# A change to a kernel

A Trainium2 kernel in raw Bass. Each change is traced through the code before it is run; then its result is given, and at the end why.

## The inputs

From the reference program:

~~~python
D_MODEL = 1024
BATCH = 1
SEQ = 256
DEPTH = 2
CHUNK = 64
Q_BLOCK = 128
N_A_LAYERS = DEPTH // 2
N_B_LAYERS = DEPTH - N_A_LAYERS
DIFF_HEADS = 8
DIFF_HEAD_DIM = D_MODEL // (2 * DIFF_HEADS)
DIFF_V_DIM = 2 * DIFF_HEAD_DIM
SB_HEADS = 16
SB_HEAD_DIM = D_MODEL // SB_HEADS
PEER_HEADS = 8
PEER_N_KEYS = 128
PEER_N_EXPERTS = PEER_N_KEYS * PEER_N_KEYS
PEER_TOPK = 16
PEER_QUERY_DIM = 128
PEER_HALF = PEER_QUERY_DIM // 2
PEER_TOKEN_BLOCK = 128
ROPE_THETA = 10000.0
LN_EPS = 1e-5
RMS_EPS = 1e-5
DEEPNORM_ALPHA = (2.0 * DEPTH) ** 0.25
DEEPNORM_BETA = (8.0 * DEPTH) ** -0.25
DEPTH_2 = 4
N_MIXERS = 3
D_FF = 4 * D_MODEL
RMS_EPS_2 = 1e-6
N_BUCKETS = 32
MAX_DISTANCE = 128
N_BIAS_HEADS = 16
A_HEADS = 16
A_HEAD_DIM = 64
IDX_HEADS = 8
IDX_DIM = 64
TOPK_MAX = 256
A_IN = A_HEADS * A_HEAD_DIM + 2 * A_HEAD_DIM + IDX_HEADS * IDX_DIM + IDX_DIM + IDX_HEADS
B_HEADS = 16
B_KV_HEADS = 4
B_HEAD_DIM = 64
WINDOW = 128
B_IN = (B_HEADS + 2 * B_KV_HEADS) * B_HEAD_DIM
def setup_inputs(seed=0):
    out = dict(first_inputs(seed))
    for name, value in second_inputs(seed + 1).items():
        if name != "x":
            out[name + "_2"] = value
    return out
def setup_inputs(seed=0):
    import zlib
    import numpy as np
    out = dict(_drawn_inputs(seed))
    spreads = {}
    factors = {'a_q_gain_2': 8.0,
     'a_k_gain_2': 8.0,
     'b_q_gain_2': 8.0,
     'b_k_gain_2': 8.0,
     'c_q_a_gain_2': 8.0,
     'c_kv_a_gain_2': 8.0,
     'c_q_gain_2': 8.0,
     'c_k_gain_2': 8.0}
    for name, (base, spread) in spreads.items():
        noise = np.random.default_rng([zlib.crc32(name.encode()), seed]).standard_normal(out[name].shape)
        drawn = base * np.exp(spread * noise) if base else spread * noise
        out[name] = __import__('jax').numpy.asarray(drawn.astype(out[name].dtype))
    for name, factor in factors.items():
        out[name] = (out[name] * factor).astype(out[name].dtype)
    return out
~~~

## The kernel

This version passes the check below. Parts that the changes do not touch are left out, as marked.

~~~python
import math
from contextlib import ExitStack
import numpy as np
import concourse.bass as bass
from concourse import mybir
F32 = mybir.dt.float32
U32 = mybir.dt.uint32
I32 = mybir.dt.int32
ALU = mybir.AluOpType
ACT = mybir.ActivationFunctionType
AX = mybir.AxisListType
P = 128
T = 256
NT = T // P
D = 1024
KB = D // P
BANK = 512
SLOTS = 4
SLOT_COLS = 512
FF = 4 * D
FB = FF // P
HD = 64
HEADS = 16
DIFF_V = 128
PEER_HEADS, PEER_KEYS, TOPK, SEL = 8, 128, 16, 128
IDX_HEADS, K_SEL = 8, 64
KV_HEADS = 4
Q_RANK, KV_RANK, NOPE, ROPE, QK = 256, 128, 64, 32, 96
WINDOW = 128
N_BUCKETS, MAX_DISTANCE = 32, 128
A_IN = HEADS * HD + 2 * HD + IDX_HEADS * HD + HD + IDX_HEADS
B_IN = (HEADS + 2 * KV_HEADS) * HD
C_IN = Q_RANK + KV_RANK + ROPE
ALPHA = 4.0 ** 0.25
LAMBDA_INIT = 0.8 - 0.6 * math.exp(-0.3 * 0)
LN_EPS = 1e-5
RMS_EPS = 1e-5
RMS_EPS_2 = 1e-6
GAIN_ROWS = 2 * 4 * KB + Q_RANK // P + KV_RANK // P
MASKED = -1e30
TAKEN = -3e38
# ... lines 42 to 44 left out
ROUNDER = 1.5 * 2 ** 23
PI_BELOW = 3.1415925
CONSTS_LOADED = 16 * 11
GATHER_SLOTS = 8
GATHER_HALF = GATHER_SLOTS // 2
INDEX_SETS = 4
GATHERS_A_PASS = INDEX_SETS * GATHER_HALF
CONST_COLS = {}
_at = 0
for _name, _width in (("identity", P), ("flip", P), ("chunk_mask", NT * T), ("causal_mask", NT * T),
                      ("window_mask", T), ("stick_mask", 384), ("later", P), ("ones", P),
# ... lines 56 to 59 left out
CONST_WIDTH = _at
SMALL_COLS = {}
# ... lines 62 to 66 left out
SMALL_WIDTH = _at
def constants():
    c = np.zeros((P, CONST_WIDTH), np.float32)
    def put(name, value):
        at, width = CONST_COLS[name]
        c[:value.shape[0], at:at + width] = value.reshape(value.shape[0], width)
# ... lines 73 to 103 left out
    def __init__(self, sem):
        self.sem, self.total = sem, 0
    def plan(self, n=1):
        before = self.total
        self.total += n
        return before
class Group:
    def __init__(self, bank, filled, freed):
        self.bank, self.filled, self.freed, self.free = bank, filled, freed, freed - 1
class Chunk:
    pass
def build(nc, A, out):
    es = ExitStack()
    with es:
        def sb(name, shape, dt=F32):
            return es.enter_context(nc.sbuf_tensor(name, shape, dt))
        def sem(name):
            return es.enter_context(nc.semaphore(name))
# ... lines 122 to 125 left out
        heads_arena = sb("heads_arena", [P, FB * T])
# ... lines 127 to 130 left out
        gathered = arena[:, :].rearrange("p (s d) -> p s d", d=D)
# ... lines 132 to 138 left out
        scratch = sb("scratch", [P, 12 * T])
# ... lines 140 to 149 left out
        rstd = sb("rstd", [P, 64])
        sums = sb("sums", [P, 64])
# ... lines 152 to 161 left out
        scores = y[:, :, 0:2048]
        cand = y[:, 0, 2048:3072], y[:, 1, 2048:3072]
        peer_k = heads_arena[:, HEADS * T:2 * HEADS * T]
        match = peer_k[:, 0:2048]
        p_at = [2048]
        def peer_tile(width, dt=F32):
            a = peer_k[:, p_at[0]:p_at[0] + width]
            p_at[0] += width
            return a if dt == F32 else a.bitcast(dt)
        top_v = peer_tile(256)
        top_i = peer_tile(256, U32)
        top_if = peer_tile(256)
        best_v = peer_tile(SEL)
        best_i = peer_tile(SEL, U32)
        part_i = peer_tile(SEL, U32)
        part_f = peer_tile(SEL)
        first_id = peer_tile(SEL)
        second_id = peer_tile(SEL)
        unused = scratch[:, 0:D]
        dots = scratch[:, D:D + SEL]
        gelu = scratch[:, D + SEL:D + 2 * SEL]
        gates = scratch[:, D + 2 * SEL:D + 4 * SEL].rearrange("p (t e) -> p t e", t=NT)
        expert = scratch[:, D + 4 * SEL:D + 6 * SEL].bitcast(U32).rearrange("p (t e) -> p t e", t=NT)
        expert_now = sb("expert_now", [P, INDEX_SETS, GATHER_HALF], U32)
        psum = [es.enter_context(nc.psum_tensor(f"psum{b}", [P, BANK], F32)) for b in range(8)]
        rel_bias = sb("rel_bias", [P, HEADS])
        bias_mirrored = heads_arena[:, 0:HEADS * T].rearrange("p (h k) -> p h k", h=HEADS)
# ... lines 189 to 191 left out
        bias_rows = nc.dram_tensor("bias_rows", (HEADS, 384), F32, kind="Internal").ap()
        def const_at(name):
            at, width = CONST_COLS[name]
            return const[:, at:at + width]
        def small_at(name):
            at, width = SMALL_COLS[name]
            return small[:, at:at + width]
        identity = const_at("identity")
# ... lines 200 to 204 left out
        def over(ap, n):
            return ap.unsqueeze(1).broadcast_to([ap.shape[0], n, ap.shape[1]])
        def each(ap, n):
            return ap.unsqueeze(2).broadcast_to([ap.shape[0], ap.shape[1], n])
        psum_filled = [sem(f"psum_filled{b}") for b in range(8)]
        psum_freed = [sem(f"psum_freed{b}") for b in range(8)]
        weight_loaded = [sem(f"weight_loaded{s}") for s in range(SLOTS)]
        weight_used = [sem(f"weight_used{s}") for s in range(SLOTS)]
        gather_landed = [sem(f"gather_landed{s}") for s in range(GATHER_SLOTS)]
# ... lines 214 to 221 left out
        dve_step = sem("dve_step")
# ... lines 223 to 243 left out
        gate_asked = Counter(sem("gate_asked"))
        gate_given = Counter(sem("gate_given"))
        routed = Counter(sem("routed"))
        dots_ready = Counter(sem("dots_ready"))
        gelu_ready = Counter(sem("gelu_ready"))
        expert_copied = Counter(sem("expert_copied"))
        slot_free = Counter(sem("slot_free"))
        hidden_step = sem("hidden_step")
        fills, frees = [0] * 8, [0] * 8
        slot_uses, slot_release = [0] * SLOTS, [None] * SLOTS
        uses_signalled = [0] * SLOTS
        turn = [0]
        def group(bank, times=1, fill=True):
            g = Group(bank, fills[bank] + 1, frees[bank] + 1)
            fills[bank] += times if fill else 0
            frees[bank] += times
            return g
# ... lines 261 to 270 left out
        def column_chunks(matrix, n):
            v = matrix.rearrange("(k p) n -> p k n", p=P)
            return [(v[:, :, at:min(at + SLOT_COLS, n)], KB, min(SLOT_COLS, n - at)) for at in range(0, n, SLOT_COLS)]
# ... lines 274 to 303 left out
            def __init__(self, parts):
                self.groups = [(srcs, dst, group(n % 8)) for n, (srcs, dst) in enumerate(parts)]
                self.last = self.groups[-1][2]
        def turn_to(src, dst, blocks=KB, width=P):
            parts = []
            for t in range(NT):
                for b in range(0, blocks, 4):
                    n = min(4, blocks - b)
                    parts.append(([src[:, t, (b + j) * width:(b + j + 1) * width] for j in range(n)],
                                  dst[0:width, b:b + n, t * P:(t + 1) * P]))
            return parts
# ... lines 315 to 324 left out
            def __init__(self):
                n = HEADS
                self.log0, self.sp0, self.w0 = stick_log_ready.plan(n), stick_sp_ready.plan(n), stick_w_ready.plan(n)
                self.e0, self.a0, self.done0 = stick_e_ready.plan(n), stick_a_ready.plan(n), unit_done.plan(n)
                self.s = [group(u % 2) for u in range(n)]
                self.t = [group(2 + u % 2) for u in range(n)]
                self.v = [[group(4 + 2 * h + t, fill=False) for t in range(NT)] for h in range(2)]
        class Index:
            def __init__(self):
                self.used0 = relu_used.plan(NT * IDX_HEADS)
                self.s = [group(u % 4) for u in range(NT * IDX_HEADS)]
# ... lines 336 to 363 left out
        class Peer:
            def __init__(self, layer):
# ... lines 366 to 368 left out
                                      for b in range(0, PEER_HEADS, 4)])
                self.q = ProjectionT(column_chunks(A["peer_w_q"][layer], D))
                self.s = [[group(4 * t + b) for b in range(4)] for t in range(NT)]
                self.gate0, self.routed0 = gate_asked.plan(NT), routed.plan(NT)
                gate_given.plan(NT)
                self.dots0 = dots_ready.plan(NT)
                gelu_ready.plan(NT)
                self.copied0 = expert_copied.plan(NT * 2 * (SEL // GATHER_HALF))
                self.gather0 = slot_free.plan(NT * 2 * SEL)
        slot_free.plan(0)
        k96 = y[:, :, HEADS * QK:2 * HEADS * QK]
        x_loaded_turn = Turn(turn_to(x, xT))
        diff_in = Projection(column_chunks(A["w_qkv_a"][0], 3 * D))
# ... lines 382 to 463 left out
            def half(h):
                return slice(HD * (h % 2), HD * (h % 2) + HD)
# ... lines 466 to 479 left out
        KINDS = ("selected", "window", "latent")
        def unit(u):
            return u % HEADS, u // HEADS, (u // HEADS + 1) * P
# ... lines 483 to 485 left out
            def load_small(name, src):
                at, width = SMALL_COLS[name]
                sp.dma_start(small[:, at:at + width], src.partition_broadcast(P)).then_inc(consts_loaded, 16)
            def load_weights(p):
                for c in p.chunks:
                    if c.after:
                        sp.wait_ge(*c.after)
                    sp.dma_start(c.view, c.src).then_inc(weight_loaded[c.slot], 16)
            def load_ln(k):
                if k:
                    sp.wait_ge(x_ready.sem, ln_x[k])
                sp.dma_start(ln_gb[:, 0, :], A["ln_g"][k // 2, k % 2].partition_broadcast(P)).then_inc(ln_loaded, 16)
                sp.dma_start(ln_gb[:, 1, :], A["ln_b"][k // 2, k % 2].partition_broadcast(P)).then_inc(ln_loaded, 16)
            def load_keys(layer):
                for c in range(2):
                    sp.dma_start(sub_keys[:, :, c * HD:(c + 1) * HD],
                                 A["peer_sub_keys"][layer, :, c].rearrange("h k d -> k h d")).then_inc(keys_loaded, 16)
# ... lines 503 to 553 left out
        def _(pe):
            def bank_free(g):
                if g.free > 0:
                    pe.wait_ge(psum_freed[g.bank], g.free)
            def copied(g):
                pe.wait_ge(psum_freed[g.bank], g.freed)
# ... lines 560 to 616 left out
            def stick_attend(s):
                q, k, v = heads_of("stick")
                later, ones = const_at("later"), const_at("ones")
                for i in range(HEADS + 2):
                    if i < HEADS:
                        g = s.s[i]
                        bank_free(g)
                        half = slice(HD * (i % 2), HD * (i % 2) + HD)
                        pe.matmul(psum[g.bank][:, 0:T], kT[half, i // 2, 0:P], qT[half, i // 2, :], start=True, stop=True)
                        pe.matmul(psum[g.bank][:, T:384], kT[half, i // 2, P:T], qT[half, i // 2, P:T], start=True, stop=True)\
                            .then_inc(psum_filled[g.bank], 1)
                    if 0 <= i - 1 < HEADS:
                        u = i - 1
                        g = s.t[u]
                        pe.wait_ge(stick_sp_ready.sem, s.sp0 + u + 1)
                        bank_free(g)
                        sp_ = stick_sp[:, u % 2, :]
                        pe.matmul(psum[g.bank][:, 0:P], later, sp_[:, 0:P], start=True, stop=True)
                        pe.matmul(psum[g.bank][:, P:T], later, sp_[:, P:T], start=True, stop=False)
                        pe.matmul(psum[g.bank][:, P:T], ones, sp_[:, T:384], start=False, stop=True)
                        pe.matmul(psum[g.bank][:, T:384], later, sp_[:, T:384], start=True, stop=True)\
                            .then_inc(psum_filled[g.bank], 1)
                    if 0 <= i - 2 < HEADS:
                        u = i - 2
                        g0, g1 = s.v[u // 8]
                        pe.wait_ge(stick_a_ready.sem, s.a0 + u + 1)
                        if u % 8 == 0:
                            bank_free(g0)
                            bank_free(g1)
                        a = stick_a[:, u % 2, :]
                        at = slice(u % 8 * HD, u % 8 * HD + HD)
                        pe.matmul(psum[g0.bank][:, at], a[:, 0:P], v(u, 0), start=True, stop=True)
                        pe.matmul(psum[g1.bank][:, at], a[:, P:T], v(u, 0), start=True, stop=False)
                        pe.matmul(psum[g1.bank][:, at], a[:, T:384], v(u, 1), start=False, stop=True)\
                            .then_inc(unit_done.sem, 1)
            def peer(p, x_value):
                pe.wait_ge(x_ready.sem, x_value)
                turns(p.x_turn)
                pe.wait_ge(keys_loaded, 32 * (p.layer + 1))
                turns(p.key_turn)
                copied(p.x_turn.last)
                project_turned(p.q)
                copied(p.q.last)
                copied(p.key_turn.last)
                for t in range(NT):
                    for b in range(4):
                        g = p.s[t][b]
                        bank_free(g)
                        for j in range(4):
                            h, c = b % 2 * 4 + j, b // 2
                            mm = pe.matmul(psum[g.bank][:, j * P:(j + 1) * P], qT[c * HD:(c + 1) * HD, h, t * P:(t + 1) * P],
                                           keysT[c * HD:(c + 1) * HD, h, :], start=True, stop=True)
                        mm.then_inc(psum_filled[g.bank], 1)
            def index_scores(index):
                for i, g in enumerate(index.s):
                    h, t = i % IDX_HEADS, i // IDX_HEADS
                    half = slice(HD * (h % 2), HD * (h % 2) + HD)
                    bank_free(g)
                    pe.matmul(psum[g.bank][:, 0:(t + 1) * P], qT[half, KB + h // 2, t * P:(t + 1) * P],
                              kT[half, 1, 0:(t + 1) * P], start=True, stop=True).then_inc(psum_filled[g.bank], 1)
            def mlp(l):
                pe.wait_ge(in_ready.sem, l.mlp_h_ready + 1)
# ... lines 679 to 769 left out
        def _(act):
            def filled(g):
                act.wait_ge(psum_filled[g.bank], g.filled)
            def turns(turn, scales=None):
                for n, (srcs, dst, g) in enumerate(turn.groups):
                    filled(g)
                    w = srcs[0].shape[0]
                    src = psum[g.bank][0:dst.shape[0], 0:w * len(srcs)].rearrange("p (b t) -> p b t", t=w)
                    act.activation(dst, src, ACT.Copy, scale=scales[n] if scales else 1.0).then_inc(psum_freed[g.bank], 1)
            def outputs(p, to):
                for c in p.chunks:
                    for _, at, w, t, g in c.blocks:
                        filled(g)
                        act.activation(to(t, at, w), psum[g.bank][:, 0:w], ACT.Copy).then_inc(psum_freed[g.bank], 1)
            def root(k, n):
                act.wait_ge(root_asked.sem, k + 1)
                act.activation(root_out[:, 0:n], root_in[:, 0:n], ACT.Sqrt).then_inc(root_given.sem, 1)
# ... lines 787 to 819 left out
            def peer(p):
                turns(p.x_turn)
                turns(p.key_turn)
                for c in p.q.chunks:
                    for _, b, g in c.blocks:
                        filled(g)
                        act.activation(qT[:, b:b + 2, :], psum[g.bank][:, :].rearrange("p (b t) -> p b t", b=2), ACT.Copy)\
                            .then_inc(psum_freed[g.bank], 1)
                for t in range(NT):
                    for b in range(4):
                        g = p.s[t][b]
                        filled(g)
                        act.activation(scores[:, t, b * BANK:(b + 1) * BANK], psum[g.bank][:, :], ACT.Copy)\
                            .then_inc(psum_freed[g.bank], 1)
                for t in range(NT):
                    act.wait_ge(gate_asked.sem, p.gate0 + t + 1)
                    act.activation(gates[:, t, :], gates[:, t, :], ACT.Exp).then_inc(gate_given.sem, 1)
                    act.wait_ge(dots_ready.sem, p.dots0 + t + 1)
                    act.activation(gelu[:, :], dots[:, :], ACT.Gelu).then_inc(gelu_ready.sem, 1)
            def squares(base):
                for t in range(NT):
                    act.activation(o[:, t, D:2 * D], x[:, t, :], ACT.Square, accum_out=sums[:, t:t + 1])\
                        .then_inc(squares_summed.sem, 1)
# ... lines 843 to 930 left out
        def _(dve):
            steps = [0]
            def then(ins):
                steps[0] += 1
                ins.then_inc(dve_step, 1)
                dve.wait_ge(dve_step, steps[0])
            def filled(g):
                dve.wait_ge(psum_filled[g.bank], g.filled)
            def copied(g):
                dve.wait_ge(psum_freed[g.bank], g.freed)
            def roots(k, n):
                dve.wait_ge(root_given.sem, k + 1)
                then(dve.reciprocal(rstd[:, 0:n], root_out[:, 0:n]))
# ... lines 944 to 953 left out
            def rotate(v, n, width, c, s):
                r = work[:, 0:n * width].rearrange("p (n d) -> p n d", d=width)
                half = width // 2
                dve.tensor_tensor(r[:, :, 0:half], v[:, :, half:width], over(s[:, 0:half], n), ALU.mult)
                then(dve.tensor_tensor(r[:, :, half:width], v[:, :, 0:half], over(s[:, half:width], n), ALU.mult))
                then(dve.tensor_tensor(v, v, over(c, n), ALU.mult))
                then(dve.tensor_tensor(v, v, r, ALU.add))
# ... lines 961 to 1006 left out
            def add_to_x(p, scale):
                for c in p.chunks:
                    for _, at, w, t, g in c.blocks:
                        filled(g)
                        dve.scalar_tensor_tensor(x[:, t, at:at + w], x[:, t, at:at + w], scale, psum[g.bank][:, 0:w],
                                                 ALU.mult, ALU.add).then_inc(psum_freed[g.bank], 1)
                copied(p.last)
# ... lines 1014 to 1027 left out
                        then(last)
                last.then_inc(x_ready.sem, 1)
                dve.wait_ge(x_ready.sem, ln_x[k] + 1)
            def route(p, t):
                copied(p.s[t][3])
                for hc in range(2 * PEER_HEADS):
                    s = scores[:, t, hc * PEER_KEYS:(hc + 1) * PEER_KEYS]
                    for n in range(0, TOPK, 8):
                        v8, i8 = (a[:, hc * TOPK + n:hc * TOPK + n + 8] for a in (top_v, top_i))
                        then(dve.max(v8, s))
                        then(dve.max_index(i8, v8, s))
                        if n == 0:
                            then(dve.match_replace(s, v8, s, TAKEN))
                then(dve.tensor_copy(top_if, top_i))
                tops, ids = (a.rearrange("p (c h k) -> p h c k", h=PEER_HEADS, c=2) for a in (top_v, top_if))
                for n in range(2):
                    hs = slice(4 * n, 4 * n + 4)
                    then(dve.tensor_tensor(cand[n].rearrange("p (h a b) -> p h a b", h=4, a=TOPK),
                                           tops[:, hs, 0, :].unsqueeze(3).broadcast_to([P, 4, TOPK, TOPK]),
                                           tops[:, hs, 1, :].unsqueeze(2).broadcast_to([P, 4, TOPK, TOPK]), ALU.add))
                for h in range(PEER_HEADS):
                    s = cand[h // 4][:, h % 4 * 256:(h % 4 + 1) * 256]
                    for n in range(0, TOPK, 8):
                        v8, i8 = (a[:, h * TOPK + n:h * TOPK + n + 8] for a in (best_v, best_i))
                        then(dve.max(v8, s))
                        then(dve.max_index(i8, v8, s))
                        if n == 0:
                            then(dve.match_replace(s, v8, s, TAKEN))
                m3 = match.rearrange("p (r a) -> p r a", a=TOPK)
                m4 = match.rearrange("p (h r a) -> p h r a", h=PEER_HEADS, a=TOPK)
                for c, (op, amount, to) in enumerate(((ALU.logical_shift_right, 4, first_id), (ALU.bitwise_and, 15, second_id))):
                    then(dve.tensor_single_scalar(part_i, best_i, amount, op))
                    then(dve.tensor_copy(part_f, part_i))
                    then(dve.tensor_tensor(m3, each(part_f, TOPK), over(const_at("iota"), SEL), ALU.is_equal))
                    then(dve.tensor_tensor(m4, m4, ids[:, :, c, :].unsqueeze(2).broadcast_to([P, PEER_HEADS, TOPK, TOPK]), ALU.mult))
                    then(dve.tensor_reduce(to, m3, AX.X, ALU.add))
                dve.scalar_tensor_tensor(expert[:, t, :], first_id, float(PEER_KEYS), second_id, ALU.mult, ALU.add)\
                    .then_inc(routed.sem, 1)
                best = best_v.rearrange("p (h r) -> p h r", r=TOPK)
                gate = gates[:, t, :].rearrange("p (h r) -> p h r", r=TOPK)
                dve.tensor_tensor(gate, best, best[:, :, 0:1].broadcast_to([P, PEER_HEADS, TOPK]), ALU.subtract)\
                    .then_inc(gate_asked.sem, 1)
                dve.wait_ge(gate_given.sem, p.gate0 + t + 1)
                then(dve.tensor_reduce(sums[:, 0:PEER_HEADS], gate, AX.X, ALU.add))
                then(dve.reciprocal(sums[:, 0:PEER_HEADS], sums[:, 0:PEER_HEADS]))
                then(dve.tensor_tensor(gate, gate, each(sums[:, 0:PEER_HEADS], TOPK), ALU.mult))
            def experts(p, t):
                n0 = p.gather0 + 2 * t * SEL
                landed0 = 16 * ((n0) // GATHER_SLOTS)
                with dve.Fori(0, SEL // GATHER_SLOTS) as i:
                    for s in range(GATHER_SLOTS):
                        dve.wait_ge(gather_landed[s], i * 16 + (landed0 + 16))
                        dve.wait_ge(slot_free.sem, i * GATHER_SLOTS + (GATHER_SLOTS + n0 + s))
                        dve.scalar_tensor_tensor(unused[:, :], gathered[:, s, :], 1.0, x[:, t, :], ALU.mult, ALU.mult,
                                                 accum_out=dots[:, bass.ds(i * GATHER_SLOTS + s, 1)]).then_inc(slot_free.sem, 1)
                n1 = n0 + SEL
                dve.wait_ge(slot_free.sem, GATHER_SLOTS + n1)
                dve.tensor_scalar(x[:, t, :], x[:, t, :], ALPHA, None, ALU.mult).then_inc(dots_ready.sem, 1)
                dve.wait_ge(gelu_ready.sem, p.dots0 + t + 1)
                then(dve.tensor_tensor(dots[:, :], gelu[:, :], gates[:, t, :], ALU.mult))
                landed1 = 16 * (n1 // GATHER_SLOTS)
                with dve.Fori(0, SEL // GATHER_SLOTS) as i:
                    for s in range(GATHER_SLOTS):
                        dve.wait_ge(gather_landed[s], i * 16 + (landed1 + 16))
                        dve.wait_ge(slot_free.sem, i * GATHER_SLOTS + (GATHER_SLOTS + n1 + s))
                        dve.scalar_tensor_tensor(x[:, t, :], gathered[:, s, :], dots[:, bass.ds(i * GATHER_SLOTS + s, 1)],
                                                 x[:, t, :], ALU.mult, ALU.add).then_inc(slot_free.sem, 1)
                dve.wait_ge(slot_free.sem, GATHER_SLOTS + n1 + SEL)
            def peer(p):
                for t in range(NT):
                    route(p, t)
                    experts(p, t)
            def stick_attend(s):
                for i in range(HEADS + 3):
                    if i < HEADS:
                        filled(s.s[i])
                        dve.wait_ge(stick_log_ready.sem, s.log0 + i + 1)
                        if i >= 2:
                            dve.wait_ge(stick_a_ready.sem, s.a0 + i - 1)
                            filled(s.t[i - 2])
                        z, w = psum[s.s[i].bank][:, 0:384], stick_w[:, i % 2, :]
                        then(dve.scalar_tensor_tensor(w, z, 0.0, stick_log[:, i % 2, :], ALU.max, ALU.add))
                        dve.tensor_tensor(stick_sp[:, i % 2, :], w, stick_mask, ALU.mult).then_inc(stick_sp_ready.sem, 1)
                        dve.wait_ge(stick_sp_ready.sem, s.sp0 + i + 1)
                        dve.tensor_tensor(w, z, w, ALU.subtract).then_inc(psum_freed[s.s[i].bank], 1)
                    if 0 <= i - 1 < HEADS:
                        u = i - 1
                        w = stick_w[:, u % 2, :]
                        copied(s.s[u])
                        filled(s.t[u])
                        dve.tensor_tensor(w, w, psum[s.t[u].bank][:, 0:384], ALU.subtract).then_inc(psum_freed[s.t[u].bank], 1)
                    if i >= 3 and (i - 2) % 8 == 0:
                        n = (i - 2) // 8 - 1
                        dve.wait_ge(unit_done.sem, s.done0 + 8 * (n + 1))
                        for t, g in enumerate(s.v[n]):
                            dve.tensor_copy(o[:, t, n * BANK:(n + 1) * BANK], psum[g.bank][:, :]).then_inc(psum_freed[g.bank], 1)
# ... lines 1124 to 1183 left out
            def prepare_latent(l):
# ... lines 1185 to 1227 left out
                dve.tensor_copy(top8[:, 0:2], pos_f[:, :]).then_inc(in_ready.sem, 1)
            dve.memset(top8[:, :], 0.0).then_inc(slot_free.sem, GATHER_SLOTS)
            dve.memset(neg_sink[:, :], 0.0).then_inc(hidden_step, 1)
            dve.wait_ge(consts_loaded, CONSTS_LOADED)
            l4 = small_at("lambda_qk").rearrange("p (a b d) -> p a b d", a=2, b=2)
            l2 = work[:, 0:2 * HD].rearrange("p (a d) -> p a d", a=2)
            then(dve.tensor_tensor(l2, l4[:, :, 0, :], l4[:, :, 1, :], ALU.mult))
            dve.tensor_reduce(lam[:, 0:2], l2, AX.X, ALU.add).then_inc(lambda_asked, 1)
            dve.wait_ge(lambda_given, 1)
            then(dve.tensor_tensor(lam[:, 4:5], lam[:, 3:4], lam[:, 2:3], ALU.subtract))
# ... lines 1238 to 1270 left out
            for l in layers:
# ... lines 1272 to 1288 left out
                for half, gs in enumerate(l.down.groups):
                    for t, g in enumerate(gs):
                        filled(g)
                        part = x[:, t, half * BANK:(half + 1) * BANK]
                        dve.tensor_tensor(part, part, psum[g.bank][:, :], ALU.add).then_inc(psum_freed[g.bank], 1)
        @block.gpsimd
        def _(pool):
            def gathers(p, t):
                for n, table in enumerate((A["peer_u"], A["peer_v"])):
                    rows = table.rearrange("l e d -> (l e) d")
                    n0 = p.gather0 + (2 * t + n) * SEL
                    copied0 = n0 // GATHER_HALF
                    def fetch_indices(at, b):
                        pool.tensor_copy(expert_now[:, b % INDEX_SETS, :], expert[:, t, bass.ds(at, GATHER_HALF)])\
                            .then_inc(expert_copied.sem, 1)
                    def half_ring(i, b, more):
                        pool.wait_ge(slot_free.sem, i * GATHERS_A_PASS + (n0 + (b + 1) * GATHER_HALF))
                        pool.wait_ge(expert_copied.sem, i * INDEX_SETS + (copied0 + b + 1))
                        if more:
                            fetch_indices(i * GATHERS_A_PASS + (b + 1) * GATHER_HALF, b + 1)
                        for j in range(GATHER_HALF):
                            s = b % 2 * GATHER_HALF + j
                            pool.indirect_dma_start(gathered[:, s, :], None, rows,
                                                    bass.IndirectOffsetOnAxis(ap=expert_now[:, b % INDEX_SETS, j:j + 1], axis=0),
                                                    element_offset=p.layer * PEER_KEYS * PEER_KEYS * D)\
                                .then_inc(gather_landed[s], 16)
                    pool.wait_ge(slot_free.sem, n0 + GATHER_HALF)
                    pool.wait_ge(routed.sem, p.routed0 + t + 1)
                    fetch_indices(0, 0)
                    passes = SEL // GATHERS_A_PASS
                    with pool.Fori(0, passes - 1) as i:
                        for b in range(INDEX_SETS):
                            half_ring(i, b, True)
                    for b in range(INDEX_SETS):
                        half_ring(passes - 1, b, b < INDEX_SETS - 1)
            def unit_masks(l):
                for u in range(NT * HEADS):
                    h, t, nk = unit(u)
                    if u >= 3:
                        pool.wait_ge(psum_freed[l.att.s[u - 3].bank], l.att.s[u - 3].freed)
                    other = sel_mask[:, t, 0:nk] if l.kind == 0 else const_at("window_mask")[:, T - nk:T]
                    pool.tensor_tensor(masks3[:, u % 3, 0:nk], bias8[:, h, T - nk:T], other, ALU.add).then_inc(mask_ready.sem, 1)
            for t in range(NT):
                gathers(peer0, t)
            for u in range(HEADS):
                pool.wait_ge(stick_e_ready.sem, stick.e0 + u + 1)
                if u >= 2:
                    pool.wait_ge(unit_done.sem, stick.done0 + u - 1)
# ... lines 1337 to 1347 left out
_RENAMED = {"positions_2": "positions", "rel_bias_2": "rel_bias", "norm_mix_2": "norm_mix", "norm_mlp_2": "norm_mlp",
# ... lines 1349 to 1353 left out
def kernel(**inputs):
# ... lines 1355 to 1360 left out
    for name, value in list(inputs.items()) + [("const", constants())]:
        a = _np.ascontiguousarray(value)
        arrays[f"in_{name}"] = a
        args[_RENAMED.get(name, name)] = nc.dram_tensor(f"in_{name}", a.shape, _mybir.dt.from_np(a.dtype),
                                                        kind="ExternalInput").ap()
    out = nc.dram_tensor("out_y", (1, T, D), F32, kind="ExternalOutput").ap()
# ... lines 1367 to 1370 left out
~~~

## The check

Each version is built for the chip and then run in the instruction-level simulator with its race detector on. The run must end, and the outputs must be finite and agree with the reference within bounds. A version can fail by a data race, a semaphore race, a deadlock, NaN or inf, wrong values, a read of memory that it has not written, or a refusal by the build. The simulator fills memory that was never written with NaN and refuses most reads of bytes that still belong to an earlier tile.

## Change 1, to the kernel above

~~~diff
--- before.py
+++ after.py
@@ -49,6 +49,7 @@
 GATHER_HALF = GATHER_SLOTS // 2
 INDEX_SETS = 4
 GATHERS_A_PASS = INDEX_SETS * GATHER_HALF
+assert GATHERS_A_PASS == TOPK
 CONST_COLS = {}
 _at = 0
 for _name, _width in (("identity", P), ("flip", P), ("chunk_mask", NT * T), ("causal_mask", NT * T),
@@ -162,8 +163,8 @@
         scores = y[:, :, 0:2048]
         cand = y[:, 0, 2048:3072], y[:, 1, 2048:3072]
         peer_k = heads_arena[:, HEADS * T:2 * HEADS * T]
-        match = peer_k[:, 0:2048]
-        p_at = [2048]
+        match = peer_k[:, 0:2 * TOPK * TOPK]
+        p_at = [2 * TOPK * TOPK]
         def peer_tile(width, dt=F32):
             a = peer_k[:, p_at[0]:p_at[0] + width]
             p_at[0] += width
@@ -173,15 +174,15 @@
         top_if = peer_tile(256)
         best_v = peer_tile(SEL)
         best_i = peer_tile(SEL, U32)
-        part_i = peer_tile(SEL, U32)
-        part_f = peer_tile(SEL)
-        first_id = peer_tile(SEL)
-        second_id = peer_tile(SEL)
-        unused = scratch[:, 0:D]
+        part_i = peer_tile(2 * TOPK, U32)
+        part_f = peer_tile(2 * TOPK)
+        numbers = peer_tile(2 * TOPK)
+        unused = scratch[:, 0:D], heads_arena[:, 2 * HEADS * T - D:2 * HEADS * T]
         dots = scratch[:, D:D + SEL]
         gelu = scratch[:, D + SEL:D + 2 * SEL]
         gates = scratch[:, D + 2 * SEL:D + 4 * SEL].rearrange("p (t e) -> p t e", t=NT)
         expert = scratch[:, D + 4 * SEL:D + 6 * SEL].bitcast(U32).rearrange("p (t e) -> p t e", t=NT)
+        diagonal = scratch[:, D + 6 * SEL:D + 6 * SEL + GATHER_HALF * P].rearrange("p (j k) -> p j k", j=GATHER_HALF)
         expert_now = sb("expert_now", [P, INDEX_SETS, GATHER_HALF], U32)
         psum = [es.enter_context(nc.psum_tensor(f"psum{b}", [P, BANK], F32)) for b in range(8)]
         rel_bias = sb("rel_bias", [P, HEADS])
@@ -248,6 +249,9 @@
         gelu_ready = Counter(sem("gelu_ready"))
         expert_copied = Counter(sem("expert_copied"))
         slot_free = Counter(sem("slot_free"))
+        value_mixed = Counter(sem("value_mixed"))
+        weights_ready = Counter(sem("weights_ready"))
+        diagonal_ready = Counter(sem("diagonal_ready"))
         hidden_step = sem("hidden_step")
         fills, frees = [0] * 8, [0] * 8
         slot_uses, slot_release = [0] * SLOTS, [None] * SLOTS
@@ -369,12 +373,16 @@
                                       for b in range(0, PEER_HEADS, 4)])
                 self.q = ProjectionT(column_chunks(A["peer_w_q"][layer], D))
                 self.s = [[group(4 * t + b) for b in range(4)] for t in range(NT)]
-                self.gate0, self.routed0 = gate_asked.plan(NT), routed.plan(NT)
+                self.gate0, self.routed0 = gate_asked.plan(NT), routed.plan(NT * PEER_HEADS)
                 gate_given.plan(NT)
                 self.dots0 = dots_ready.plan(NT)
                 gelu_ready.plan(NT)
                 self.copied0 = expert_copied.plan(NT * 2 * (SEL // GATHER_HALF))
                 self.gather0 = slot_free.plan(NT * 2 * SEL)
+                self.mixed0 = value_mixed.plan(NT * SEL)
+                self.weights0 = weights_ready.plan(NT)
+                self.diagonal0 = diagonal_ready.plan(NT * SEL // 2)
+                self.mixed = [[group(2 * t + half, fill=False) for half in range(2)] for t in range(NT)]
         slot_free.plan(0)
         k96 = y[:, :, HEADS * QK:2 * HEADS * QK]
         x_loaded_turn = Turn(turn_to(x, xT))
@@ -667,6 +675,25 @@
                             mm = pe.matmul(psum[g.bank][:, j * P:(j + 1) * P], qT[c * HD:(c + 1) * HD, h, t * P:(t + 1) * P],
                                            keysT[c * HD:(c + 1) * HD, h, :], start=True, stop=True)
                         mm.then_inc(psum_filled[g.bank], 1)
+                for t in range(NT):
+                    mix(p, t)
+            def mix(p, t):
+                n1, d0 = p.gather0 + (2 * t + 1) * SEL, p.diagonal0 + t * SEL // 2
+                def ring(i, first=False, last=False):
+                    for j in range(GATHER_HALF):
+                        s = 2 * j + 1
+                        pe.wait_ge(gather_landed[s], i * 16 + (16 * (n1 // GATHER_SLOTS) + 16))
+                        pe.wait_ge(diagonal_ready.sem, i * GATHER_HALF + (d0 + j + 1))
+                        for half, g in enumerate(p.mixed[t]):
+                            mm = pe.matmul(psum[g.bank][:, :], diagonal[:, j, :], gathered[:, s, half * BANK:(half + 1) * BANK],
+                                           start=first and j == 0, stop=last and j == GATHER_HALF - 1)
+                        mm.then_inc(value_mixed.sem, 2)
+                for g in p.mixed[t]:
+                    bank_free(g)
+                ring(0, first=True)
+                with pe.Fori(1, SEL // GATHER_SLOTS - 1) as i:
+                    ring(i)
+                ring(SEL // GATHER_SLOTS - 1, last=True)
             def index_scores(index):
                 for i, g in enumerate(index.s):
                     h, t = i % IDX_HEADS, i // IDX_HEADS
@@ -836,6 +863,12 @@
                     act.activation(gates[:, t, :], gates[:, t, :], ACT.Exp).then_inc(gate_given.sem, 1)
                     act.wait_ge(dots_ready.sem, p.dots0 + t + 1)
                     act.activation(gelu[:, :], dots[:, :], ACT.Gelu).then_inc(gelu_ready.sem, 1)
+                    act.wait_ge(weights_ready.sem, p.weights0 + t + 1)
+                    with act.Fori(0, SEL // GATHER_SLOTS) as i:
+                        for j in range(GATHER_HALF):
+                            act.wait_ge(value_mixed.sem, i * GATHER_SLOTS + (p.mixed0 + t * SEL + 2 * (j + 1)))
+                            act.activation(diagonal[:, j, :], identity, ACT.Copy,
+                                           scale=dots[:, bass.ds(i * GATHER_SLOTS + (2 * j + 1), 1)]).then_inc(diagonal_ready.sem, 1)
             def squares(base):
                 for t in range(NT):
                     act.activation(o[:, t, D:2 * D], x[:, t, :], ACT.Square, accum_out=sums[:, t:t + 1])\
@@ -934,6 +967,12 @@
                 steps[0] += 1
                 ins.then_inc(dve_step, 1)
                 dve.wait_ge(dve_step, steps[0])
+            def mark(ins):
+                steps[0] += 1
+                ins.then_inc(dve_step, 1)
+                return steps[0]
+            def need(step):
+                dve.wait_ge(dve_step, step)
             def filled(g):
                 dve.wait_ge(psum_filled[g.bank], g.filled)
             def copied(g):
@@ -1028,75 +1067,107 @@
                         then(last)
                 last.then_inc(x_ready.sem, 1)
                 dve.wait_ge(x_ready.sem, ln_x[k] + 1)
-            def route(p, t):
-                copied(p.s[t][3])
-                for hc in range(2 * PEER_HEADS):
-                    s = scores[:, t, hc * PEER_KEYS:(hc + 1) * PEER_KEYS]
+            def route(p, t, h):
+                tops, places = (a.rearrange("p (h c k) -> p h c k", c=2, k=TOPK) for a in (top_v, top_i))
+                s = [scores[:, t, (c * PEER_HEADS + h) * PEER_KEYS:(c * PEER_HEADS + h + 1) * PEER_KEYS] for c in range(2)]
+                def top(chains):
                     for n in range(0, TOPK, 8):
-                        v8, i8 = (a[:, hc * TOPK + n:hc * TOPK + n + 8] for a in (top_v, top_i))
-                        then(dve.max(v8, s))
-                        then(dve.max_index(i8, v8, s))
+                        found = [mark(dve.max(v[:, n:n + 8], row)) for row, v, _ in chains]
+                        for (row, v, i), m in zip(chains, found):
+                            need(m)
+                            last = mark(dve.max_index(i[:, n:n + 8], v[:, n:n + 8], row))
                         if n == 0:
-                            then(dve.match_replace(s, v8, s, TAKEN))
-                then(dve.tensor_copy(top_if, top_i))
-                tops, ids = (a.rearrange("p (c h k) -> p h c k", h=PEER_HEADS, c=2) for a in (top_v, top_if))
-                for n in range(2):
-                    hs = slice(4 * n, 4 * n + 4)
-                    then(dve.tensor_tensor(cand[n].rearrange("p (h a b) -> p h a b", h=4, a=TOPK),
-                                           tops[:, hs, 0, :].unsqueeze(3).broadcast_to([P, 4, TOPK, TOPK]),
-                                           tops[:, hs, 1, :].unsqueeze(2).broadcast_to([P, 4, TOPK, TOPK]), ALU.add))
-                for h in range(PEER_HEADS):
-                    s = cand[h // 4][:, h % 4 * 256:(h % 4 + 1) * 256]
-                    for n in range(0, TOPK, 8):
-                        v8, i8 = (a[:, h * TOPK + n:h * TOPK + n + 8] for a in (best_v, best_i))
-                        then(dve.max(v8, s))
-                        then(dve.max_index(i8, v8, s))
-                        if n == 0:
-                            then(dve.match_replace(s, v8, s, TAKEN))
-                m3 = match.rearrange("p (r a) -> p r a", a=TOPK)
-                m4 = match.rearrange("p (h r a) -> p h r a", h=PEER_HEADS, a=TOPK)
-                for c, (op, amount, to) in enumerate(((ALU.logical_shift_right, 4, first_id), (ALU.bitwise_and, 15, second_id))):
-                    then(dve.tensor_single_scalar(part_i, best_i, amount, op))
-                    then(dve.tensor_copy(part_f, part_i))
-                    then(dve.tensor_tensor(m3, each(part_f, TOPK), over(const_at("iota"), SEL), ALU.is_equal))
-                    then(dve.tensor_tensor(m4, m4, ids[:, :, c, :].unsqueeze(2).broadcast_to([P, PEER_HEADS, TOPK, TOPK]), ALU.mult))
-                    then(dve.tensor_reduce(to, m3, AX.X, ALU.add))
-                dve.scalar_tensor_tensor(expert[:, t, :], first_id, float(PEER_KEYS), second_id, ALU.mult, ALU.add)\
-                    .then_inc(routed.sem, 1)
+                            need(last)
+                            for row, v, _ in chains:
+                                last = mark(dve.match_replace(row, v[:, n:n + 8], row, TAKEN))
+                            need(last)
+                    return last
+                last = top([(s[c], tops[:, h, c, :], places[:, h, c, :]) for c in range(2)])
+                candidates = cand[h // 4][:, h % 4 * 256:(h % 4 + 1) * 256]
+                summed = mark(dve.tensor_tensor(candidates.rearrange("p (a b) -> p a b", a=TOPK), each(tops[:, h, 0, :], TOPK),
+                                                over(tops[:, h, 1, :], TOPK), ALU.add))
+                need(last)
+                ids = top_if[:, h * 2 * TOPK:(h + 1) * 2 * TOPK].rearrange("p (c k) -> p c k", c=2)
+                mark(dve.tensor_copy(ids, places[:, h, :, :]))
+                need(summed)
+                best = slice(h * TOPK, (h + 1) * TOPK)
+                need(top([(candidates, best_v[:, best], best_i[:, best])]))
+                for c, (op, amount) in enumerate(((ALU.logical_shift_right, 4), (ALU.bitwise_and, 15))):
+                    last = mark(dve.tensor_single_scalar(part_i[:, c * TOPK:(c + 1) * TOPK], best_i[:, best], amount, op))
+                need(last)
+                then(dve.tensor_copy(part_f, part_i))
+                m = match.rearrange("p (c r a) -> p c r a", c=2, a=TOPK)
+                then(dve.tensor_tensor(match.rearrange("p (r a) -> p r a", a=TOPK), each(part_f, TOPK),
+                                       over(const_at("iota"), 2 * TOPK), ALU.is_equal))
+                then(dve.tensor_tensor(m, m, ids.unsqueeze(2).broadcast_to([P, 2, TOPK, TOPK]), ALU.mult))
+                then(dve.tensor_reduce(numbers, match.rearrange("p (r a) -> p r a", a=TOPK), AX.X, ALU.add))
+                dve.scalar_tensor_tensor(expert[:, t, best], numbers[:, 0:TOPK], float(PEER_KEYS), numbers[:, TOPK:2 * TOPK],
+                                         ALU.mult, ALU.add).then_inc(routed.sem, 1)
+                dve.wait_ge(routed.sem, p.routed0 + t * PEER_HEADS + h + 1)
+            def gate(p, t):
                 best = best_v.rearrange("p (h r) -> p h r", r=TOPK)
-                gate = gates[:, t, :].rearrange("p (h r) -> p h r", r=TOPK)
-                dve.tensor_tensor(gate, best, best[:, :, 0:1].broadcast_to([P, PEER_HEADS, TOPK]), ALU.subtract)\
+                g = gates[:, t, :].rearrange("p (h r) -> p h r", r=TOPK)
+                dve.tensor_tensor(g, best, best[:, :, 0:1].broadcast_to([P, PEER_HEADS, TOPK]), ALU.subtract)\
                     .then_inc(gate_asked.sem, 1)
                 dve.wait_ge(gate_given.sem, p.gate0 + t + 1)
-                then(dve.tensor_reduce(sums[:, 0:PEER_HEADS], gate, AX.X, ALU.add))
+                then(dve.tensor_reduce(sums[:, 0:PEER_HEADS], g, AX.X, ALU.add))
                 then(dve.reciprocal(sums[:, 0:PEER_HEADS], sums[:, 0:PEER_HEADS]))
-                then(dve.tensor_tensor(gate, gate, each(sums[:, 0:PEER_HEADS], TOPK), ALU.mult))
-            def experts(p, t):
-                n0 = p.gather0 + 2 * t * SEL
-                landed0 = 16 * ((n0) // GATHER_SLOTS)
-                with dve.Fori(0, SEL // GATHER_SLOTS) as i:
+                then(dve.tensor_tensor(g, g, each(sums[:, 0:PEER_HEADS], TOPK), ALU.mult))
+            def products(p, t, h):
+                n0 = p.gather0 + 2 * t * SEL + h * TOPK
+                with dve.Fori(0, TOPK // GATHER_SLOTS) as i:
                     for s in range(GATHER_SLOTS):
-                        dve.wait_ge(gather_landed[s], i * 16 + (landed0 + 16))
-                        dve.wait_ge(slot_free.sem, i * GATHER_SLOTS + (GATHER_SLOTS + n0 + s))
-                        dve.scalar_tensor_tensor(unused[:, :], gathered[:, s, :], 1.0, x[:, t, :], ALU.mult, ALU.mult,
-                                                 accum_out=dots[:, bass.ds(i * GATHER_SLOTS + s, 1)]).then_inc(slot_free.sem, 1)
-                n1 = n0 + SEL
-                dve.wait_ge(slot_free.sem, GATHER_SLOTS + n1)
+                        dve.wait_ge(gather_landed[s], i * 16 + (16 * (n0 // GATHER_SLOTS) + 16))
+                        dve.wait_ge(slot_free.sem, i * GATHER_SLOTS + (GATHER_SLOTS + n0 + s - 1))
+                        dve.scalar_tensor_tensor(unused[s % 2], gathered[:, s, :], 1.0, x[:, t, :], ALU.mult, ALU.mult,
+                                                 accum_out=dots[:, bass.ds(i * GATHER_SLOTS + (h * TOPK + s), 1)])\
+                            .then_inc(slot_free.sem, 1)
+            def weigh(p, t):
+                dve.wait_ge(slot_free.sem, GATHER_SLOTS + p.gather0 + (2 * t + 1) * SEL)
                 dve.tensor_scalar(x[:, t, :], x[:, t, :], ALPHA, None, ALU.mult).then_inc(dots_ready.sem, 1)
                 dve.wait_ge(gelu_ready.sem, p.dots0 + t + 1)
-                then(dve.tensor_tensor(dots[:, :], gelu[:, :], gates[:, t, :], ALU.mult))
-                landed1 = 16 * (n1 // GATHER_SLOTS)
-                with dve.Fori(0, SEL // GATHER_SLOTS) as i:
-                    for s in range(GATHER_SLOTS):
-                        dve.wait_ge(gather_landed[s], i * 16 + (landed1 + 16))
+                dve.tensor_tensor(dots[:, :], gelu[:, :], gates[:, t, :], ALU.mult).then_inc(weights_ready.sem, 1)
+                dve.wait_ge(weights_ready.sem, p.weights0 + t + 1)
+            def mix(p, t, h):
+                n1 = p.gather0 + (2 * t + 1) * SEL + h * TOPK
+                with dve.Fori(0, TOPK // GATHER_SLOTS) as i:
+                    for s in range(0, GATHER_SLOTS, 2):
+                        dve.wait_ge(gather_landed[s], i * 16 + (16 * (n1 // GATHER_SLOTS) + 16))
                         dve.wait_ge(slot_free.sem, i * GATHER_SLOTS + (GATHER_SLOTS + n1 + s))
-                        dve.scalar_tensor_tensor(x[:, t, :], gathered[:, s, :], dots[:, bass.ds(i * GATHER_SLOTS + s, 1)],
-                                                 x[:, t, :], ALU.mult, ALU.add).then_inc(slot_free.sem, 1)
-                dve.wait_ge(slot_free.sem, GATHER_SLOTS + n1 + SEL)
+                        dve.scalar_tensor_tensor(x[:, t, :], gathered[:, s, :],
+                                                 dots[:, bass.ds(i * GATHER_SLOTS + (h * TOPK + s), 1)],
+                                                 x[:, t, :], ALU.mult, ALU.add).then_inc(slot_free.sem, 2)
+            def add_mixed(p, t):
+                dve.wait_ge(value_mixed.sem, GATHER_SLOTS + p.mixed0 + (t + 1) * SEL)
+                dve.wait_ge(slot_free.sem, GATHER_SLOTS + p.gather0 + (2 * t + 2) * SEL)
+                for half, g in enumerate(p.mixed[t]):
+                    part = x[:, t, half * BANK:(half + 1) * BANK]
+                    dve.tensor_tensor(part, part, psum[g.bank][:, :], ALU.add).then_inc(psum_freed[g.bank], 1)
             def peer(p):
-                for t in range(NT):
-                    route(p, t)
-                    experts(p, t)
+                copied(p.s[0][3])
+                route(p, 0, 0)
+                for h in range(PEER_HEADS):
+                    if h + 1 < PEER_HEADS:
+                        route(p, 0, h + 1)
+                    products(p, 0, h)
+                gate(p, 0)
+                weigh(p, 0)
+                copied(p.s[1][3])
+                for h in range(PEER_HEADS):
+                    mix(p, 0, h)
+                    route(p, 1, h)
+                dve.wait_ge(diagonal_ready.sem, p.diagonal0 + SEL // 2)
+                products(p, 1, 0)
+                add_mixed(p, 0)
+                for h in range(1, PEER_HEADS):
+                    products(p, 1, h)
+                gate(p, 1)
+                weigh(p, 1)
+                for h in range(PEER_HEADS):
+                    mix(p, 1, h)
+                add_mixed(p, 1)
+                for g in p.mixed[1]:
+                    copied(g)
             def stick_attend(s):
                 for i in range(HEADS + 3):
                     if i < HEADS:
@@ -1228,6 +1299,7 @@
                 dve.tensor_copy(top8[:, 0:2], pos_f[:, :]).then_inc(in_ready.sem, 1)
             dve.memset(top8[:, :], 0.0).then_inc(slot_free.sem, GATHER_SLOTS)
             dve.memset(neg_sink[:, :], 0.0).then_inc(hidden_step, 1)
+            dve.memset(rstd[:, :], 0.0).then_inc(value_mixed.sem, GATHER_SLOTS)
             dve.wait_ge(consts_loaded, CONSTS_LOADED)
             l4 = small_at("lambda_qk").rearrange("p (a b d) -> p a b d", a=2, b=2)
             l2 = work[:, 0:2 * HD].rearrange("p (a d) -> p a d", a=2)
@@ -1297,12 +1369,15 @@
                 for n, table in enumerate((A["peer_u"], A["peer_v"])):
                     rows = table.rearrange("l e d -> (l e) d")
                     n0 = p.gather0 + (2 * t + n) * SEL
+                    mixed0 = p.mixed0 + t * SEL
                     copied0 = n0 // GATHER_HALF
                     def fetch_indices(at, b):
                         pool.tensor_copy(expert_now[:, b % INDEX_SETS, :], expert[:, t, bass.ds(at, GATHER_HALF)])\
                             .then_inc(expert_copied.sem, 1)
-                    def half_ring(i, b, more):
+                    def half_ring(i, b, more=True, mixed=False):
                         pool.wait_ge(slot_free.sem, i * GATHERS_A_PASS + (n0 + (b + 1) * GATHER_HALF))
+                        if mixed:
+                            pool.wait_ge(value_mixed.sem, i * GATHERS_A_PASS + (mixed0 + (b + 1) * GATHER_HALF))
                         pool.wait_ge(expert_copied.sem, i * INDEX_SETS + (copied0 + b + 1))
                         if more:
                             fetch_indices(i * GATHERS_A_PASS + (b + 1) * GATHER_HALF, b + 1)
@@ -1312,15 +1387,23 @@
                                                     bass.IndirectOffsetOnAxis(ap=expert_now[:, b % INDEX_SETS, j:j + 1], axis=0),
                                                     element_offset=p.layer * PEER_KEYS * PEER_KEYS * D)\
                                 .then_inc(gather_landed[s], 16)
+                    def next_head(i, b):
+                        if b == INDEX_SETS - 1:
+                            pool.wait_ge(routed.sem, i + (p.routed0 + t * PEER_HEADS + 2))
                     pool.wait_ge(slot_free.sem, n0 + GATHER_HALF)
-                    pool.wait_ge(routed.sem, p.routed0 + t + 1)
+                    pool.wait_ge(routed.sem, p.routed0 + t * PEER_HEADS + 1)
+                    if n == 0 and n0 > 0:
+                        pool.wait_ge(value_mixed.sem, mixed0 + GATHER_HALF)
                     fetch_indices(0, 0)
-                    passes = SEL // GATHERS_A_PASS
-                    with pool.Fori(0, passes - 1) as i:
+                    for b in range(INDEX_SETS):
+                        next_head(0, b)
+                        half_ring(0, b, mixed=(n == 1 or b < 2))
+                    with pool.Fori(1, PEER_HEADS - 1) as i:
                         for b in range(INDEX_SETS):
-                            half_ring(i, b, True)
+                            next_head(i, b)
+                            half_ring(i, b, mixed=(n == 1))
                     for b in range(INDEX_SETS):
-                        half_ring(passes - 1, b, b < INDEX_SETS - 1)
+                        half_ring(PEER_HEADS - 1, b, more=(b < INDEX_SETS - 1), mixed=(n == 1))
             def unit_masks(l):
                 for u in range(NT * HEADS):
                     h, t, nk = unit(u)
~~~

### Trace

1. The diff, in order.
 - An assert that `GATHERS_A_PASS == TOPK`: 4·4 = 16.
 - `match` shrinks to 512 columns. `part_i`, `part_f` and `numbers` are 32 wide. `unused` becomes two buffers, and `diagonal` is new in `scratch`.
 - Semaphores `value_mixed`, `weights_ready`, `diagonal_ready`.
 - `Peer`: `routed` planned 16, three new bases, groups `mixed` on banks 0..3.
 - PE: `mix`. ACT: a diagonal loop.
 - DVE: `mark`/`need`; `route` per head; `gate`, `products`, `weigh`, `mix`, `add_mixed`; a new order in `peer`.
 - DVE start: memset of `rstd`, `value_mixed` += 8.
 - Pool: waits on `value_mixed`, and on `routed` per head.

2. Space. Peer tiles: 512+3·256+2·128+3·32 = 1632 of 4096 columns. `unused[1]` is heads_arena 7168..8192, which is peer_k columns 3072..4096, so there is no overlap. `diagonal` is scratch 1792..2304 of 3072, just behind `expert` (1536..1792). `unused[0]` is 0..1024. Other aliases of these buffers are partly left out; the DVE waits at both ends of `peer` bound the new accesses.

3. Route layout. PE puts head `b % 2 * 4 + j`, side `b // 2` at column block c·8+h. The new code reads `(c * PEER_HEADS + h) * PEER_KEYS`, the same. `top_v` and `top_i` are now (h c k), and both reads use that order. `ids` is [P,2,16]; `match` is [P,2,16,16]; `numbers` is [P,32] with side 0 first. `expert[:, t, best]` keeps h·16+r. `iota` repeats 32 times against 32 rows.

4. Are dependent DVE steps fenced? The Trainium skill (VectorE page) warns that the DRAIN does not make a same-engine read-after-write safe. In `top`, each `max_index` follows `need(m)` of its own `max`. `match_replace` follows `need(last)`, and the second `max` follows another. The `ids` copy is only marked, but the next `top` needs later step numbers before `ids` is read. The VectorE queue is strict FIFO, so a count reached covers earlier marks. Both `part_i` writes precede `need(last)`, and the rest use `then`. `routed` is waited per head. Closed.

5. `products`: global gather m brings `slot_free` to 8+m+1. Slot s waits 8+n0+s-1, so m = n0+s-2 is complete, and that is the last writer of `unused[s % 2]`. At s=0, h=1, t=0: wait 23, gather 14 done, even parity. At t=1, h=0: wait 8+256-1 = 263. The mixes step by 2 from 262 to 264, so all of them are done before `dots` is overwritten.

6. Ring release in the value phase. DVE takes slots 0,2,4,6 at 2 each, PE takes 1,3,5,7 at 2 each. Pool's half b needs `slot_free >= n1+4(b+1)` and `value_mixed >= mixed0+4(b+1)`.
 - b=0: `value_mixed` 4 is below the start value 8. The earlier users were products, covered by `slot_free`.
 - b=2: 12 = 8+4, so PE has finished slots 1 and 3; `slot_free` n1+12 means slots 0 and 2 are finished.
 - Pass 3, b=1: 48+8 = 56 = 8+48, PE's ring 5 done, the last occupant of slots 5 and 7.
 - Pass 7, b=3: 112+16 = 128 = 8+120, ring 14 done.
 - t=1, n=0, b=0: 128+4 = 132, slots 1 and 3 of ring 15; b=1: 136, all. From b=2 the old occupants are products.

7. Index sets. Can `fetch_indices(0, 0)` overwrite a set whose gathers are still reading? Its last user is four halves back. `slot_free >= n0+4` covers its even slots, and the added `value_mixed >= mixed0 + GATHER_HALF` its odd ones. Inside `half_ring`, set b+1 was used by half b-3, and half b waits for half b-2. Copies are 1+31 = 32 per table, as `copied0 = n0 // 4` expects.

8. Head waits. At i=0, b=3, columns 16..19 are fetched after `routed` reaches 2. At i=6, it must reach 8; i=7 fetches nothing at b=3. Its harmless-looking wait does exist, though: `next_head` is not called in the last loop, so no wait for a ninth head is made. DVE issues route(h+1) before products(h), so gathers 12..15 of head h can start.

9. Diagonal ring. ACT at i, j waits `mixed0 + 128t + 8i + 2(j+1)`. PE's ring i-1, step j leaves 8+8(i-1)+2(j+1), equal. First trip: 2, below 8. Last, i=15, j=3: 128, ring 14 done. At t=1, i=0, j=0: 130 = 8+120+2. PE waits `4i+d0+j+1`, exactly ACT's count; d0 steps by 64. All 64 increments of t=0 precede the first t=1 wait.

10. Does `dots` change under ACT? ACT starts after `weights_ready`; DVE rewrites after `diagonal_ready.sem, p.diagonal0 + SEL // 2`. For the second layer, add_mixed waits for PE's last product, which waited for ACT's last diagonal.

11. PSUM. `mixed[t]` has banks 0,1 then 2,3, planned after the score groups. `bank_free` waits for ACT's score copies. `start` is true only for the first product, and each output is a whole 2 KiB bank, so the clear stays in its bank. The increment sits on the second half's matmul; PE matmuls complete in program order by the skill's TensorE page. `add_mixed` waits 8+mixed0+128(t+1), the full sum. `fill=False` leaves `psum_filled` counts alone, and each bank gets one `psum_freed`. The final `copied(g)` covers x.

12. Cycle? DVE mix(0,h) needs gathers; Pool needs DVE's own mixes and PE; PE needs ACT; ACT needs `weights_ready`, already given, and PE's prior ring. None needs a t=1 route, and PE and ACT do nothing in between. DVE's `diagonal_ready` wait follows all eight mixes.

13. Semaphore ownership. `value_mixed` first gets 8 from DVE. PE's increments depend on ACT, which depends on a later DVE increment, so they cannot mingle. `slot_free` remains DVE's. `gather_landed[s]` has one gather in flight, its waiter being PE for odd slots in the value phase; release is as in step 6.

14. Operands. ACT reads SBUF `identity` with a per-partition `dots` column; `turns` already passes a `scale` beside `ACT.Copy`, and DVE already takes a register-offset column. PE reads SBUF fp32 [128,128] and [128,512]. All slots and diagonals are written first. `gate(p, 0)` reads `best_v` before route(1,0) rewrites it.

15. Correct arithmetic: dots times rows, even ones in x and odd ones in PSUM, are added once; x is scaled before both.

16. Nothing found. The riskiest new access is PE's read of the odd slots while Pool refills them, closed by `pool.wait_ge(value_mixed.sem, ...)` with the count of step 6. The remaining doubt is left-out aliases of `scratch` and the arenas, and the register-offset scale on ACT. The forecast is a pass.

Verdict before the run: it passes the check (chance of passing: 83 in 100).

### Result

The version passed the check.

## Why change 1 passed

A near version deadlocked:

~~~text
DeadlockException: Deadlock detected!
simulate(): machine quiescent with 19 timeline(s) still parked — deadlock:
  core 0 I-10413: parked on SemWait { wait: SyncWait { sync_type: semaphore, id: 100, ant_name: Some("psum_filled0"), wait_mode: sem_ge_imm, wait_value: Some(27), wait_reg: None }, receive_overhead_ns: 11 }
  core 0 I-104: parked on SemWait { wait: SyncWait { sync_type: semaphore, id: 101, ant_name: Some("psum_filled1"), wait_mode: sem_ge_imm, wait_value: Some(24), wait_reg: None }, receive_overhead_ns: 0 }
[cut]
~~~

From that version to this one:

~~~diff
--- before.py
+++ after.py
@@ -383,5 +383,5 @@
                 self.weights0 = weights_ready.plan(NT)
                 self.diagonal0 = diagonal_ready.plan(NT * SEL // 2)
-                self.mixed = [[group(2 * t + half) for half in range(2)] for t in range(NT)]
+                self.mixed = [[group(2 * t + half, fill=False) for half in range(2)] for t in range(NT)]
         slot_free.plan(0)
         k96 = y[:, :, HEADS * QK:2 * HEADS * QK]
~~~

The easiest place to break was the bookkeeping of PSUM fills. `group` does `fills[bank] += times if fill else 0`, and each later group on that bank waits for `fills[bank] + 1`. The new `mix` on PE never increments `psum_filled`: its matmuls end in `mm.then_inc(value_mixed.sem, 2)`, and `add_mixed` waits on `value_mixed` instead. So `group(2 * t + half, fill=False)` must leave the fill count alone. `psum_freed` still balances, because `add_mixed` gives each of banks 0 to 3 the one increment that `frees[bank] += times` plans.

The near version differs only in lacking `fill=False`. Each Peer then plans one fill on each of banks 0 to 3 that no instruction makes, and later waits on those banks ask for too much. The message shows two parked waits, `psum_filled0` at 27 and `psum_filled1` at 24. They are likely later users of banks 0 and 1. The message names no engine, and left-out groups keep 27 and 24 from being recounted.

The rule comes from the code: a planned semaphore count that later waits are built on must, with any offset that the waits add, equal the increments issued. The ring holds too. In the value phase Pool refills a slot only after waiting on both `slot_free` (DVE, even slots) and `value_mixed` (PE, odd slots), as in pass 3, b=1: 48+8 = 56 = 8+48, which is PE's rings 0 to 5.

The trace in hindsight. The forecast was right. Step 11 decided it with "`fill=False` leaves `psum_filled` counts alone", though it did not name the later waits that would starve otherwise. Steps 6, 7, 9 and 13 cover the ring, the index sets, `value_mixed` and `diagonal_ready`, and their numbers recount.

Step 8 is false where it says "Its harmless-looking wait does exist": the last loop calls only `half_ring`, so head 7's pass has no `next_head` wait, as the same step then states.

Step 14 rested on `turns` for the ACT scale operand, and step 2 on left-out aliases. The simulator pass settles both for this check only. Chip behaviour was not run.

To carry over. When a new PSUM group signals completion on its own semaphore, check that the planner counts neither a fill nor a free that no instruction issues, because the surplus stalls a later user of the same bank.
